# A change to a kernel

A Trainium2 kernel in raw Bass. Each change is traced through the code before it is run; then its result is given, and at the end why.

## The inputs

From the reference program:

~~~python
D_MODEL = 1024
BATCH = 1
SEQ = 256
DEPTH = 1
ATT_Q_HEADS = 8
ATT_KV_HEADS = 2
ATT_HEAD_DIM = 64
WINDOW = 128
ATT_BLOCK = 128
GLA_HEADS = 4
GLA_DK = 64
GLA_DV = 128
GLA_GATE_RANK = 16
GLA_GATE_NORMALIZER = 16.0
GLA_CHUNK = 64
N_EXPERTS = 32
TOP_K = 4
D_EXPERT = 1024
SWIGLU_LIMIT = 7.0
SWIGLU_ALPHA = 1.702
MOE_BLOCK = 128
NORM_EPS = 1e-6
ATT_WIDTH = ATT_Q_HEADS * ATT_HEAD_DIM
ATT_KV_WIDTH = ATT_KV_HEADS * ATT_HEAD_DIM
GLA_K_WIDTH = GLA_HEADS * GLA_DK
GLA_V_WIDTH = GLA_HEADS * GLA_DV
MIX_WIDTH = ATT_WIDTH + GLA_V_WIDTH
IN_SPLITS = (ATT_WIDTH, ATT_KV_WIDTH, ATT_KV_WIDTH, GLA_K_WIDTH, GLA_K_WIDTH, GLA_V_WIDTH, GLA_V_WIDTH, GLA_GATE_RANK)
IN_WIDTH = 2 * ATT_WIDTH + 2 * ATT_KV_WIDTH + 2 * GLA_K_WIDTH + 2 * GLA_V_WIDTH + GLA_GATE_RANK - ATT_WIDTH
D_FF = 2816
A_HEADS = 8
A_HEAD_DIM = 64
A_WIDTH = A_HEADS * A_HEAD_DIM
MOBA_BLOCK = 256
MOBA_TOPK = 3
Q_CHUNK = 64
G_GROUPS = 8
G_CHUNK = 128
G_WIDTH = 512
G_GROUP_DIM = G_WIDTH // G_GROUPS
def setup_inputs(seed=0):
    out = dict(first_inputs(seed))
    for name, value in second_inputs(seed + 1).items():
        if name != "x":
            out[name + "_2"] = value
    return out
def setup_inputs(seed=0):
    import zlib
    import numpy as np
    out = dict(_drawn_inputs(seed))
    spreads = {}
    factors = {'g_post_mix': 4.626,
     'g_post_ffn': 8.0,
     'g_gla_norm': 2.715,
     'sinks': 4.359,
     'b_router': 3.606,
     'b_mlp1': 7.807,
     'b_mlp2': 8.0,
     'ffn1_norm_2': 2.792,
     'mix_norm_2': 2.812,
     'gmlp_ln_g_2': 8.0,
     'gmlp_ln_b_2': 45.82,
     'gmlp_b_s_2': 3.798,
     'b_gate_2': 8.0,
     'ffn2_norm_2': 3.149}
    for name, (base, spread) in spreads.items():
        noise = np.random.default_rng([zlib.crc32(name.encode()), seed]).standard_normal(out[name].shape)
        drawn = base * np.exp(spread * noise) if base else spread * noise
        out[name] = __import__('jax').numpy.asarray(drawn.astype(out[name].dtype))
    for name, factor in factors.items():
        out[name] = (out[name] * factor).astype(out[name].dtype)
    return out
~~~

## The kernel

This version passes the check below. Parts that the changes do not touch are left out, as marked.

~~~python
from contextlib import ExitStack
import concourse.bass as bass
from concourse import mybir
F32 = mybir.dt.float32
F32R = mybir.dt.float32r
U32 = mybir.dt.uint32
I32 = mybir.dt.int32
ALU = mybir.AluOpType
ACT = mybir.ActivationFunctionType
AX = mybir.AxisListType
P = 128
S = 256
D = 1024
TT = S // P
KC = D // P
HALF = 512
EPS = 1e-6
NEG = -1e30
QH, KVH, HD = 8, 2, 64
GH, DK, DV, RANK = 4, 64, 128, 16
CH = 64
NCH = S // CH
E, TOPK = 32, 4
CAP = 64
MAXB = S // CAP
MAXOVER = S * TOPK // CAP
LIMIT, ALPHA = 7.0, 1.702
GATE_NORM = 16.0
FF = 2816
FB = FF // 256
GW, GG = 512, 8
SLOTS = 12
RAW, PAIRS = 4, 3
N_ADA = 6 * 4
N_MIX1 = N_ADA + 10 + 4
N_MOE = 12
C_MOE = N_MIX1
C_FFN1 = C_MOE + N_MOE * E
C_MIX2 = C_FFN1 + 3 * FB
C_FFN2 = C_MIX2 + 26
N_FFN = 3 * FB
def build(nc, a, out):
    ctx = ExitStack()
    with ctx:
        sb = lambda name, shape, dt=F32: ctx.enter_context(nc.sbuf_tensor(name, shape, dt))
        sem = lambda name: ctx.enter_context(nc.semaphore(name))
        PS = ctx.enter_context(nc.psum_tensor("PS", [P, 8, HALF], F32))
        X = sb("X", [P, TT, D])
        H = sb("H", [P, TT, D])
        HT = sb("HT", [P, KC, S])
        mod = sb("mod", [P, 6, D])
        gains = sb("gains", [P, 4, D])
        ss = sb("ss", [P, TT])
# ... lines 54 to 58 left out
        before = sb("before", [P, P])
# ... lines 60 to 67 left out
        with ExitStack() as first_block:
            ring = first_block.enter_context(nc.sbuf_tensor("ring", [P, SLOTS, 2048], F32))
            scr = first_block.enter_context(nc.sbuf_tensor("scr", [P, 9440], F32))
# ... lines 71 to 77 left out
        def cut(*shape, at, parts=P, of=None):
            n = 1
            for x in shape:
                n *= x
            v = (scr if of is None else of)[0:parts, at:at + n]
            if len(shape) == 1:
                return v
            names = "abcd"[:len(shape)]
            return v.rearrange(f"p ({' '.join(names)}) -> p {' '.join(names)}",
                               **{c: x for c, x in zip(names[1:], shape[1:])})
# ... lines 88 to 116 left out
        st = cut(3, 2, DV, at=7632)
# ... lines 118 to 121 left out
        PT = cut(2, HALF, at=6608)
# ... lines 123 to 147 left out
        G = cut(TT, E, at=392)
        Sel = cut(TT, E, at=456)
        oh = cut(TT, TOPK, E, at=520)
        rk = cut(TT, E, at=776)
        GT = cut(S, at=840)[0:E, :]
# ... lines 153 to 170 left out
        ys = gains[:, 0, 0:HALF]
# ... lines 172 to 175 left out
        weights_used = sem("weights_used")
        over_landed = [sem(f"over_landed{s}") for s in range(SLOTS)]
        over_used = sem("over_used")
# ... lines 179 to 189 left out
        x_ver = sem("x_ver")
        sq_ready = sem("sq_ready")
        var_ready = sem("var_ready")
        std_ready = sem("std_ready")
# ... lines 194 to 207 left out
        r_pe, r_dve, r_act = sem("r_pe"), sem("r_dve"), sem("r_act")
# ... lines 209 to 225 left out
                self.xs = sem(tag + "xs")
# ... lines 227 to 233 left out
                self.ys = sem(tag + "ys")
# ... lines 235 to 246 left out
        def landing(n):
            if n < C_FFN1:
                return landed[n % SLOTS], 16 * (n // SLOTS + 1)
            return landed2[(n - C_FFN1) % RAW], 16 * ((n - C_FFN1) // RAW + 1)
        two_rows = lambda w, j, c0=0: (slot_k2, w[:, 2 * j:2 * j + 2, c0:c0 + D])
        columns = lambda w, c0, n=256: (slot_k8, w[:, :, c0:c0 + n])
        def chunks_mix1():
            ada = lambda m: [two_rows(w_ada, j, m * D) for j in range(4)]
            win = [columns(w_in, 256 * c) for c in range(5)] + [columns(w_in, 2304, RANK)] + \
                [columns(w_in, 256 * c) for c in range(5, 9)]
            return ada(0) + ada(1) + win + ada(2) + ada(3) + ada(4) + ada(5) + \
                [two_rows(w_out, j) for j in range(4)]
        C_IN1, C_OUT1 = 8, N_MIX1 - 4
        ADA_CHUNK = (0, 4, 18, 22, 26, 30)
        ADA_BANKS = ((1, 2), (3, 5), (3, 2), (3, 2), (3, 2), (3, 0))
        def chunks_mix2():
            w_in2, w_g, w_o = kp(a["w_in_2"][0]), kp(a["w_gate_2"][0]), kp(a["w_out_2"][0])
            wa, wg = kp(a["w_branch_attn_2"][0]), kp(a["w_branch_gmlp_2"][0])
            gates = [(slot_k4, w_g[:, 4 * j:4 * j + 4, s * HALF:(s + 1) * HALF]) for s in range(4) for j in range(2)]
            return [columns(w_in2, 256 * c) for c in range(10)] + gates + \
                [two_rows(w, j) for w in (wa, wg) for j in range(2)] + [two_rows(w_o, j) for j in range(4)]
        C_GATE2, C_BR2, C_OUT2 = C_MIX2 + 10, C_MIX2 + 18, C_MIX2 + 22
        FFN_LOOPS, FFN_UNROLL = (FB - 1) // 4, 4
        FFN_TAIL = range(1 + FFN_LOOPS * FFN_UNROLL, FB)
# ... lines 271 to 274 left out
        def _(sp):
            def load(n, chunk):
                view, src = chunk
                if n >= C_FFN1:
                    sp.wait_ge(lo_ready, n - C_FFN1 + 1)
                elif n >= SLOTS:
                    sp.wait_ge(weights_used, n - SLOTS + 1)
                sp.dma_start(view(n)[:, :, 0:src.shape[2]], src).then_inc(landing(n)[0], 16)
            for n, c in enumerate(chunks_mix1()):
                load(n, c)
            def expert_chunk(e, j):
                if j < 8:
                    half, k = j // 4, j % 4
                    src = a["w_mlp1"][0, bass.ds(e, 1), 2 * k * P:(2 * k + 2) * P, half * D:(half + 1) * D]
                else:
                    k = j - 8
                    src = a["w_mlp2"][0, bass.ds(e, 1), 2 * k * P:(2 * k + 2) * P, :]
                return src.rearrange("e (k p) n -> p (e k) n", p=P)
            with sp.Fori(0, E) as e:
                for j in range(N_MOE):
                    n = C_MOE + j
                    sp.wait_ge(weights_used, e * N_MOE + (n - SLOTS + 1))
                    sp.dma_start(slot_k2(n), expert_chunk(e, j)).then_inc(landed[n % SLOTS], 16)
            sp.wait_ge(r_dve, R_LIST)
            n_over = sp.value_load(listi[0:1, 32:33], min_val=0, max_val=MAXOVER)
            with sp.If(n_over > 0):
                sp.wait_ge(weights_used, C_FFN1)
                sp.sem_inc(over_used, SLOTS)
                with sp.Fori(0, n_over) as i:
                    e = sp.value_load(listi[0:1, bass.ds(i, 1)], min_val=0, max_val=E - 1)
                    for j in range(N_MOE):
                        n = C_MOE + j
                        sp.wait_ge(over_used, i * N_MOE + (j + 1))
                        sp.dma_start(slot_k2(n), expert_chunk(e, j)).then_inc(over_landed[n % SLOTS], 16)
                sp.wait_ge(acc_done, 1)
            def ffn(c0, wg, wu, wd):
                def put(n, dst, src, i):
                    need = n - C_FFN1 + 1
                    sp.wait_ge(lo_ready, need if i is None else i * (3 * FFN_UNROLL) + need)
                    sp.dma_start(dst(n), src).then_inc(landing(n)[0], 16)
                def gate_up(b, i=None):
                    at = b * 256 if i is None else i * (256 * FFN_UNROLL) + b * 256
                    put(gate_chunk(c0, b), slot_k8, kp(wg)[:, :, bass.ds(at, 256)], i)
                    put(up_chunk(c0, b), slot_k8, kp(wu)[:, :, bass.ds(at, 256)], i)
                def down(b, i=None):
                    at = b * 256 if i is None else i * (256 * FFN_UNROLL) + b * 256
                    put(down_chunk(c0, b), slot_k2, kp(wd[bass.ds(at, 256), :]), i)
                gate_up(0)
                with sp.Fori(0, FFN_LOOPS) as i:
                    for b in range(1, 1 + FFN_UNROLL):
                        gate_up(b, i)
                        down(b - 1, i)
                for b in FFN_TAIL:
                    gate_up(b)
                    down(b - 1)
                down(FB - 1)
            sp.wait_ge(weights_used, C_FFN1)
            sp.sem_inc(lo_ready, RAW)
            ffn(C_FFN1, a["ffn1_w_gate_2"][0], a["ffn1_w_up_2"][0], a["ffn1_w_down_2"][0])
# ... lines 334 to 336 left out
            for t in range(TT):
                sp.wait_ge(x_ver, 5 * TT + t + 1)
                sp.dma_start(out[0, t * P:(t + 1) * P, :], H[:, t, :]).then_inc(stored, 16)
            sp.wait_ge(stored, 16 * TT)
        @block.gpsimd
        def _(pool):
            steps = [0]
            def step(ins):
                ins.then_inc(consts, 1)
                steps[0] += 1
# ... lines 347 to 361 left out
            def select(t, pattern, op, fill, base, cm):
                step(pool.affine_select(out=t, in_=t, compare_op=op, fill=fill, base=base,
                                        pattern=pattern, channel_multiplier=cm))
# ... lines 365 to 391 left out
            pool.dma_start(wsr, a["gmlp_w_s_2"][0].rearrange("g i j -> i g j")).then_inc(load_mix2, 16)
            pool.dma_start(bgate, row(a["b_gate_2"][0])).then_inc(load_mix2, 16)
            pool.dma_start(lng, row(a["gmlp_ln_g_2"][0])).then_inc(load_mix2, 16)
            pool.dma_start(lnb, row(a["gmlp_ln_b_2"][0])).then_inc(load_mix2, 16)
            pool.dma_start(bsT, a["gmlp_b_s_2"][0].rearrange("g i -> i g"),
                           allow_slow_non_contiguous=True).then_inc(load_mix2, 16)
            pool.wait_ge(load_mix2, 5 * 16)
            pool.affine_select(out=wsr, in_=wsr, compare_op=ALU.is_ge, fill=0.0, base=0,
                               pattern=[[0, GG], [-1, P]], channel_multiplier=1).then_inc(m2_pool, 1)
            pool.wait_ge(x_ver, 3 * TT)
            for m, g in ((3, "ffn2_norm_2"), (0, "final_norm_2")):
                src = a[g][0] if m == 3 else a[g]
                pool.dma_start(gains[:, m, :], row(src)).then_inc(load_gains3, 16)
        UNITS = [(0, 0, (0, 1, 2, 3)), (0, 1, (0, 1, 2, 3)),
                 (1, 0, (0, 1)), (1, 0, (2, 3)), (1, 1, (0, 1)), (1, 1, (2, 3))]
        NU = len(UNITS)
        SCB, TPB, OB = 4, 6, 2
        ATTN = [(qT, kT2, lambda b: b // 2, va, lambda b, par: (b // 2) * HD),
                (q2T, k2T, lambda b: b, v2, lambda b, par: (2 * b + par) * HD)]
        SCORES, PROBT = (sc, sc2), (PT, PT2)
        MASKS = ((causal0, window1), (causal0, causal1))
        @block.tensor
        def _(pe):
            def arrived(n):
                pe.wait_ge(*landing(n))
            def ada_part(m, bank):
                for j in range(4):
                    n = ADA_CHUNK[m] + j
                    arrived(n)
                    for k in range(2):
                        for h in range(2):
                            g = 32 * (2 * k + h)
                            mm = pe.matmul(PS[g:g + 32, bank, :], cb[:, 2 * j + k, :],
                                           slot_k2(n)[:, k, h * HALF:(h + 1) * HALF], start=(j == 0), stop=(j == 3))
                    mm.then_inc(weights_used, 1)
            def ada_sum(m, banks):
                pe.wait_ge(ada_sb, m + 1)
                for h in range(2):
                    pe.matmul(PS[:, banks[h], :], pick[:, h, :], apart, start=True, stop=True).then_inc(ada_ps, 1)
            def turn(stage):
                for t in range(TT):
                    pe.wait_ge(h_ready, TT * stage + t + 1)
                    for hf in range(2):
                        for k in range(4):
# ... lines 436 to 438 left out
                if stage < 2:
                    pe.wait_ge(turn_act, TT * (stage + 1))
                    pe.wait_ge(turn_dve, TT * (stage + 1))
                else:
                    pe.wait_ge(ht_lo, 2 * TT * (stage - 1))
            def cols_out(n, c0, M, bank, off):
                for k in range(KC):
                    mm = pe.matmul(PS[0:M, bank, off:off + S], slot_k8(n)[:, k, c0:c0 + M], HT[:, k, :],
                                   start=(k == 0), stop=(k == KC - 1))
                return mm
            def rows_out(n, c0, N, t, bank, off):
                for k in range(KC):
                    mm = pe.matmul(PS[:, bank, off:off + N], HT[:, k, t * P:(t + 1) * P],
                                   slot_k8(n)[:, k, c0:c0 + N], start=(k == 0), stop=(k == KC - 1))
                return mm
            def two_cols(n, bank):
                arrived(n)
                cols_out(n, 0, P, bank, 0)
                cols_out(n, P, P, bank, S).then_inc(weights_used, 1)
            def two_tiles(n, bank):
                arrived(n)
                rows_out(n, 0, S, 0, bank, 0)
                rows_out(n, 0, S, 1, bank, S).then_inc(weights_used, 1)
            def wide(n0, n_chunks, src, b0):
                for j in range(n_chunks):
                    arrived(n0 + j)
                    for k in range(2):
                        for t in range(TT):
                            for h in range(2):
                                mm = pe.matmul(PS[:, b0 + 2 * t + h, :], src[:, 2 * j + k, t * P:(t + 1) * P],
                                               slot_k2(n0 + j)[:, k, h * HALF:(h + 1) * HALF],
                                               start=(j == 0 and k == 0), stop=(j == n_chunks - 1 and k == 1))
                    mm.then_inc(weights_used, 1)
            def attention(z, fill):
                q, kk, kb, v, vc = ATTN[z]
                def scores(u):
                    n, par, blks = UNITS[u]
                    W = P * (n + 1)
                    if u >= 2:
                        pe.wait_ge(s_sc[z], u - 1)
                    for i, b in enumerate(blks):
                        mm = pe.matmul(PS[:, SCB + u % 2, i * W:(i + 1) * W],
                                       q[par * HD:(par + 1) * HD, b, n * P:(n + 1) * P],
                                       kk[par * HD:(par + 1) * HD, kb(b), 0:W], start=True, stop=True)
                    mm.then_inc(s_ps[z], 1)
                def turn_probs(u):
                    pe.wait_ge(s_p[z], u + 1)
                    if u >= 2:
                        pe.wait_ge(s_tev[z], u - 1)
                    for i in range(4):
                        mm = pe.transpose(PS[:, TPB + u % 2, i * P:(i + 1) * P],
                                          SCORES[z][:, u % 2, i * P:(i + 1) * P], ident[:])
                    mm.then_inc(s_tps[z], 1)
                def values(u):
                    n, par, blks = UNITS[u]
                    pe.wait_ge(s_tev[z], u + 1)
                    for i, b in enumerate(blks):
                        for kt in range(n + 1):
                            at = (i * (n + 1) + kt) * P
                            mm = pe.matmul(PS[par * HD:(par + 1) * HD, OB + b // 2, (b % 2) * S + n * P:(b % 2) * S + (n + 1) * P],
                                           v[:, kt, vc(b, par):vc(b, par) + HD], PROBT[z][:, u % 2, at:at + P],
                                           start=(kt == 0), stop=(kt == n))
                    mm.then_inc(s_o[z], 1)
# ... lines 502 to 611 left out
                for k in range(KC):
                    mm = pe.matmul(PS[:, 4, t * E:(t + 1) * E], HT[:, k, t * P:(t + 1) * P], wr[:, k, :],
                                   start=(k == 0), stop=(k == KC - 1))
            mm.then_inc(r_pe, 1)
            pe.wait_ge(r_dve, R_SEL)
            pe.matmul(PS[:, 5, 0:E], before[:], Sel[:, 0, :], start=True, stop=True)
            for at, second in ((E, before), (2 * E, ones)):
                pe.matmul(PS[:, 5, at:at + E], ones[:], Sel[:, 0, :], start=True, stop=False)
                pe.matmul(PS[:, 5, at:at + E], second[:], Sel[:, 1, :], start=False, stop=True)
            for t in range(TT):
                mm = pe.transpose(PS[0:E, 6, t * P:(t + 1) * P], G[:, t, :], ident[:])
            mm.then_inc(r_pe, 1)
            pe.wait_ge(r_dve, R_RANK)
            for t in range(TT):
                for h in range(2):
                    pe.matmul(PS[:, 2 * t + h, :], GT[:, t * P:(t + 1) * P], b2[:, h * HALF:(h + 1) * HALF],
                              start=True, stop=False, skip_group_check=True)
            def scatter(last=False):
                for t in range(TT):
                    for h in range(2):
                        mm = pe.matmul(PS[:, 2 * t + h, :], selgT[h * CAP:(h + 1) * CAP, t, :],
                                       ys[h * CAP:(h + 1) * CAP, :], start=False, stop=last, skip_group_check=True)
                return mm
            def expert_pass(s, i):
                def chunk(j):
                    n = C_MOE + j
                    pe.wait_ge(s.landed[n % SLOTS], i * 16 + 16 * (s.landed0[j] + 1))
                    return slot_k2(n)
                pe.wait_ge(s.sel, i + 1)
                for k in range(KC):
                    for t in range(TT):
                        mm = pe.matmul(PS[:, 7, k * CAP:(k + 1) * CAP], H[:, t, k * P:(k + 1) * P], sel[:, t, :],
                                       start=(t == 0), stop=(t == 1))
                mm.then_inc(s.gather, 1)
                pe.wait_ge(s.ys, i + 1)
                scatter()
                pe.wait_ge(s.xs, i + 1)
                for h in range(2):
                    for c in range(2):
                        bias = b1[:, h * D:(h + 1) * D].rearrange("e (f c) -> e c f", c=2)[:, c, :]
                        pe.matmul(PS[c * CAP:(c + 1) * CAP, 4 + h, :], eh, bias, start=True, stop=False)
                    for j in range(4):
                        w = chunk(4 * h + j).rearrange("p k (f c) -> p k c f", c=2)
                        for k in range(2):
                            for c in range(2):
                                mm = pe.matmul(PS[c * CAP:(c + 1) * CAP, 4 + h, :], xsT[:, 2 * j + k, :], w[:, k, c, :],
                                               start=False, stop=(j == 3 and k == 1))
                        mm.then_inc(s.used, 1)
                for t in range(TT):
                    mm = pe.transpose(PS[:, 7, t * P:(t + 1) * P], selg[:, t].rearrange("p a b -> p (a b)"), ident[:])
                mm.then_inc(s.selps, 1)
# ... lines 663 to 681 left out
            with pe.Fori(0, E) as i:
                expert_pass(main, i)
            pe.wait_ge(main.ys, E + 1)
            pe.wait_ge(r_dve, R_LIST)
            n_over = pe.value_load(listi[0:1, 32:33], min_val=0, max_val=MAXOVER)
            with pe.If(n_over > 0):
                with pe.Fori(0, n_over) as i:
                    expert_pass(over, i)
                pe.wait_ge(over.ys, n_over + 1)
            scatter(last=True).then_inc(acc_done, 1)
            def split(n, k, i=None):
                at = n - C_FFN1
                need = RAW + at + 1
                pe.wait_ge(lo_ready, need if i is None else i * (3 * FFN_UNROLL) + need)
                return [w[:, at % PAIRS, :].rearrange("p (k n) -> p k n", k=k) for w in (w_hi, w_lo)]
            def product(dst, stationary, moving, first=True, last=True):
                (k_n, s_hi, s_lo), (m_hi, m_lo) = stationary, moving
                for k in range(k_n):
                    for j, (x, y) in enumerate(((s_hi, m_hi), (s_hi, m_lo), (s_lo, m_hi))):
                        mm = pe.matmul(dst, x(k), y(k), start=(first and k == 0 and j == 0),
                                       stop=(last and k == k_n - 1 and j == 2))
                return mm
            def columns_split(n, bank, i=None):
                hi, lo = split(n, 8, i)
                for m in range(2):
                    cols = slice(m * P, (m + 1) * P)
                    mm = product(PS[:, bank, m * S:(m + 1) * S],
                                 (KC, lambda k: hi[:, k, cols], lambda k: lo[:, k, cols]),
                                 (lambda k: HT_hi[:, k, :], lambda k: HT_lo[:, k, :]))
                mm.then_inc(weights_used, 1)
            def rows_split(n, bank):
                hi, lo = split(n, 8)
                for t in range(TT):
                    toks = slice(t * P, (t + 1) * P)
                    mm = product(PS[:, bank, t * S:(t + 1) * S],
                                 (KC, lambda k: HT_hi[:, k, toks], lambda k: HT_lo[:, k, toks]),
                                 (lambda k: hi[:, k, :], lambda k: lo[:, k, :]))
                mm.then_inc(weights_used, 1)
            def gate_split(c):
                j = c % 2
                hi, lo = split(C_GATE2 + c, 4)
                for t in range(TT):
                    toks = slice(t * P, (t + 1) * P)
                    mm = product(PS[:, t, :], (4, lambda k: HT_hi[:, 4 * j + k, toks], lambda k: HT_lo[:, 4 * j + k, toks]),
                                 (lambda k: hi[:, k, :], lambda k: lo[:, k, :]), first=(j == 0), last=(j == 1))
                mm.then_inc(weights_used, 1)
            def wide_split(n0, n_chunks, src, b0):
                for j in range(n_chunks):
                    hi, lo = split(n0 + j, 2)
                    for k in range(2):
                        for t in range(TT):
                            x_hi, x_lo = [x[:, 2 * j + k, t * P:(t + 1) * P] for x in src]
                            for x, w in ((x_hi, hi), (x_hi, lo), (x_lo, hi)):
                                for h in range(2):
                                    mm = pe.matmul(PS[:, b0 + 2 * t + h, :], x, w[:, k, h * HALF:(h + 1) * HALF],
                                                   start=(j == 0 and k == 0 and x is x_hi and w is hi),
                                                   stop=(j == n_chunks - 1 and k == 1 and x is x_lo))
                    mm.then_inc(weights_used, 1)
            def ffn(c0, f):
                def gate_up(b, i=None):
                    for u, n in enumerate((gate_chunk(c0, b), up_chunk(c0, b))):
                        columns_split(n, 4 + 2 * (b % 2) + u, i)
                def down(b, i=None, last=False):
                    n = down_chunk(c0, b)
                    need = FB * f + b + 1
                    pe.wait_ge(ffn_a, need if i is None else i * FFN_UNROLL + need)
                    hi, lo = split(n, 2, i)
                    for m in range(2):
                        for t in range(TT):
                            for x, w in ((fa_hi, hi), (fa_hi, lo), (fa_lo, hi)):
                                for h in range(2):
                                    mm = pe.matmul(PS[:, 2 * t + h, :], x[:, b % 2, m, t * P:(t + 1) * P],
                                                   w[:, m, h * HALF:(h + 1) * HALF], start=False,
                                                   stop=(last and m == 1 and x is fa_lo), skip_group_check=True)
                    mm.then_inc(weights_used, 1)
                gate_up(0)
                zero_bank()
                with pe.Fori(0, FFN_LOOPS) as i:
                    for b in range(1, 1 + FFN_UNROLL):
                        gate_up(b, i)
                        down(b - 1, i)
                for b in FFN_TAIL:
                    gate_up(b)
                    down(b - 1)
                down(FB - 1, last=True)
            def zero_bank():
                for b in range(4):
                    pe.matmul(PS[:, b, :], zeros[0:1, 0:P], zeros[0:1, :], start=True, stop=False, skip_group_check=True)
# ... lines 770 to 781 left out
            def gates(c):
                if c >= 2 and c % 2 == 0:
                    pe.wait_ge(g2_dve, c // 2)
                gate_split(c)
# ... lines 786 to 811 left out
            turn(5)
            ffn(C_FFN2, 1)
        @block.scalar
        def _(act):
            count = [0]
            def link(ins):
                count[0] += 1
                ins.then_inc(act_step, 1)
                act.wait_ge(act_step, count[0])
            def norm(stage, src):
                for t in range(TT):
                    act.activation(H[:, t, :], src(t), ACT.Square, accum_out=ss[:, t:t + 1]).then_inc(sq_ready, 1)
                act.wait_ge(var_ready, stage + 1)
                act.activation(ss[:], ss[:], ACT.Sqrt).then_inc(std_ready, 1)
            def turned(stage):
                for t in range(TT):
                    act.wait_ge(turn_ps, 4 * stage + 2 * t + 1)
                    act.activation(HT[:, 0:4, t * P:(t + 1) * P], bank4(4 + 2 * t), ACT.Copy).then_inc(turn_act, 1)
            def turned_split(stage):
                for t in range(TT):
                    for hf in range(2):
                        act.wait_ge(turn_ps, 4 * stage + 2 * t + hf + 1)
                        act.activation(HT_hi[:, 4 * hf:4 * hf + 4, t * P:(t + 1) * P], bank4(4 + 2 * t + hf),
                                       ACT.Copy).then_inc(ht_hi, 1)
            def bank4(b):
                return PS[:, b, :].rearrange("p (k n) -> p k n", k=4)
            def bank2(b):
                return PS[:, b, :].rearrange("p (k n) -> p k n", k=2)
            def attention(z, dst, fill):
                def exps(u):
                    n, par, blks = UNITS[u]
                    W = P * (n + 1)
                    act.wait_ge(s_sc[z], u + 1)
                    if z == 0:
                        act.activation(am[:, u % 2, 3, 0:len(blks)], am[:, u % 2, 3, 0:len(blks)], ACT.Exp)
                    for i in range(len(blks)):
                        p = SCORES[z][:, u % 2, i * W:(i + 1) * W]
                        ins = act.activation(p, p, ACT.Exp, bias=am[:, u % 2, 1, i:i + 1], accum_out=am[:, u % 2, 2, i:i + 1])
                    ins.then_inc(s_exp[z], 1)
                def evac(u):
                    act.wait_ge(s_tps[z], u + 1)
                    if u >= 2:
                        act.wait_ge(s_o[z], u - 1)
                    act.activation(PROBT[z][:, u % 2, :], PS[:, TPB + u % 2, :], ACT.Copy).then_inc(s_tev[z], 1)
# ... lines 856 to 866 left out
            def ada(m, bank):
                act.wait_ge(weights_used, ADA_CHUNK[m] + 4)
                if m:
                    act.wait_ge(ada_ps, 2 * m)
                act.activation(apart, PS[:, bank, :], ACT.Copy).then_inc(ada_sb, 1)
# ... lines 872 to 885 left out
            def project(u):
                if u < 3:
                    return
                act.wait_ge(weights_used, C_IN1 + 4 + u)
                c = (u - 3) % 2
                if u in (3, 4):
                    act.activation(gv[:, :, c * S:(c + 1) * S], bank2(u % 2), ACT.Copy).then_inc(ev1_act, 1)
                elif u in (5, 6):
                    act.activation(gg[:, :, c * S:(c + 1) * S], bank2(u % 2), ACT.Silu).then_inc(ev1_act, 1)
# ... lines 895 to 923 left out
            ada(5, 3)
            act.wait_ge(gla_dve, G_VAR)
            act.activation(gst, gst, ACT.Sqrt).then_inc(gla_act, 1)
            act.wait_ge(gla_pe, 6)
            for b in range(2):
                act.activation(mixT[:, 4 + 2 * b:6 + 2 * b, :], bank2(6 + b), ACT.Copy).then_inc(gla_act, 1)
            psum_row = lambda t: PS[:, 2 * t:2 * t + 2, :].rearrange("p a b -> p (a b)")
            act.wait_ge(weights_used, N_MIX1)
            norm(1, psum_row)
            act.wait_ge(x_ver, TT)
            norm(2, lambda t: X[:, t, :])
            turned(1)
            act.wait_ge(r_dve, 1)
            for t in range(TT):
                ins = act.activation(gat[:, t, 0:TOPK], top8[:, t, 0:TOPK], ACT.Exp, bias=ssum[:, t:t + 1],
                                     accum_out=ssum[:, 2 + t:3 + t])
            ins.then_inc(r_act, 1)
            def expert_pass(s, i):
                def sigmoid(h):
                    act.wait_ge(s.xg[h], i + 1)
                    act.activation(sg, xg, ACT.Sigmoid, scale=ALPHA).then_inc(s.sg[h], 1)
                def hidden(h):
                    act.wait_ge(s.aps[h], i + 1)
                    off = 256 * (1 - h)
                    act.activation(aT[:, h].rearrange("p a b -> p (a b)"), PS[:, 7, off:off + 256], ACT.Copy).then_inc(s.at[h], 1)
                act.wait_ge(s.gather, i + 1)
                act.activation(xsT.rearrange("p a b -> p (a b)"), PS[:, 7, :], ACT.Copy).then_inc(s.xs, 1)
                sigmoid(0)
                act.wait_ge(s.selps, i + 1)
# ... lines 953 to 955 left out
                hidden(1)
                act.wait_ge(s.used, i * N_MOE + (s.used0 + N_MOE))
                act.activation(ys, PS[:, 6, :], ACT.Copy).then_inc(s.ys, 1)
            with act.Fori(0, E) as i:
                expert_pass(main, i)
            act.wait_ge(r_dve, R_LIST)
            n_over = act.value_load(listi[0:1, 32:33], min_val=0, max_val=MAXOVER)
            with act.If(n_over > 0):
# ... lines 964 to 968 left out
            def high(n, i=None):
                at = n - C_FFN1
                act.wait_ge(landed2[at % RAW], 16 * (at // RAW + 1) + (0 if i is None else i * (16 * 3 * FFN_UNROLL // RAW)))
                if at >= PAIRS:
                    used = n - PAIRS + 1
                    act.wait_ge(weights_used, used if i is None else i * (3 * FFN_UNROLL) + used)
                act.activation(w_hi[:, at % PAIRS, :], raw(n), ACT.Copy).then_inc(hi_ready, 1)
            def ffn(c0, f):
                def silu(b, i=None):
                    plus = lambda n, k: n if i is None else i * k + n
                    act.wait_ge(weights_used, plus(up_chunk(c0, b) + 1, 3 * FFN_UNROLL))
                    if FB * f + b:
                        act.wait_ge(ffn_a, plus(FB * f + b, FFN_UNROLL))
                    act.activation(fs, PS[:, 4 + 2 * (b % 2), :], ACT.Silu).then_inc(ffn_sg, 1)
                def block_of(b, i=None):
                    for n in range(3):
                        high(c0 + 3 * b + n, i)
                    silu(b, i)
                if f == 0:
                    high(c0 + 1)
                high(c0 + 2)
                silu(0)
                with act.Fori(0, FFN_LOOPS) as i:
                    for b in range(1, 1 + FFN_UNROLL):
                        block_of(b, i)
                for b in FFN_TAIL:
                    block_of(b)
            act.wait_ge(x_ver, 2 * TT)
            norm(4, lambda t: X[:, t, :])
            high(C_FFN1)
            turned_split(2)
            ffn(C_FFN1, 0)
            high(C_MIX2)
            high(C_MIX2 + 1)
            act.wait_ge(x_ver, 3 * TT)
            norm(5, lambda t: X[:, t, :])
            turned_split(3)
            for c in range(2, 10):
                high(C_MIX2 + c)
            for c in range(4):
                act.wait_ge(weights_used, C_MIX2 + 7 + c)
                dst = (zu, zv)[c // 2]
                act.activation(dst[:, :, (c % 2) * S:(c % 2 + 1) * S], bank2((6 + c) % 8),
                               ACT.Gelu_apprx_tanh).then_inc(ev2_act, 1)
                if c < 2:
# ... lines 1014 to 1016 left out
            act.wait_ge(m2_dve, 1)
            act.activation(lnv[:, :, 7], lnv[:, :, 7], ACT.Sqrt).then_inc(m2_act, 1)
            act.wait_ge(m2_pe, 1)
            for b in range(2):
# ... lines 1021 to 1028 left out
            for b in range(2):
                act.activation(gm_hi[:, 2 * b:2 * b + 2, :], bank2(4 + b), ACT.Copy).then_inc(m2_act, 1)
            high(C_OUT2)
            high(C_OUT2 + 1)
            turned_split(4)
            high(C_OUT2 + 2)
            high(C_OUT2 + 3)
            high(C_FFN2)
            high(C_FFN2 + 1)
            act.wait_ge(x_ver, 4 * TT)
            norm(6, lambda t: X[:, t, :])
            turned_split(5)
            ffn(C_FFN2, 1)
            act.wait_ge(x_ver, 5 * TT)
            norm(7, lambda t: X[:, t, :])
        @block.vector
        def _(dve):
            count = [0]
            def link(ins):
                count[0] += 1
                ins.then_inc(dve_step, 1)
                dve.wait_ge(dve_step, count[0])
            def bank4(b):
                return PS[:, b, :].rearrange("p (k n) -> p k n", k=4)
            def bank2(b):
                return PS[:, b, :].rearrange("p (k n) -> p k n", k=2)
            psum_row = lambda t: PS[:, 2 * t:2 * t + 2, :].rearrange("p a b -> p (a b)")
            def deviations(stage):
                dve.wait_ge(sq_ready, TT * (stage + 1))
                dve.tensor_scalar(ss[:], ss[:], 1.0 / D, EPS, ALU.mult, ALU.add).then_inc(var_ready, 1)
                dve.wait_ge(std_ready, stage + 1)
                link(dve.reciprocal(ss[:], ss[:]))
            def norm(stage, gain, shift=None, done=h_ready):
                deviations(stage)
                for t in range(TT):
                    ins = dve.scalar_tensor_tensor(out=H[:, t, :], in0=X[:, t, :], scalar=ss[:, t:t + 1], in1=gain,
                                                   op0=ALU.mult, op1=ALU.mult)
                    if shift is not None:
                        link(ins)
                        ins = dve.tensor_tensor(H[:, t, :], H[:, t, :], shift, ALU.add)
                    ins.then_inc(done, 1)
            def norm_add(stage, gain):
                deviations(stage)
                for t in range(TT):
                    link(dve.scalar_tensor_tensor(out=H[:, t, :], in0=psum_row(t), scalar=ss[:, t:t + 1], in1=gain,
                                                  op0=ALU.mult, op1=ALU.mult))
                    dve.tensor_tensor(X[:, t, :], X[:, t, :], H[:, t, :], ALU.add).then_inc(x_ver, 1)
            def add(scale):
                for t in range(TT):
                    dve.scalar_tensor_tensor(out=X[:, t, :], in0=psum_row(t), scalar=scale, in1=X[:, t, :],
                                             op0=ALU.mult, op1=ALU.add).then_inc(x_ver, 1)
            def turned(stage):
                for t in range(TT):
                    dve.wait_ge(turn_ps, 4 * stage + 2 * t + 2)
                    dve.tensor_copy(HT[:, 4:8, t * P:(t + 1) * P], bank4(5 + 2 * t)).then_inc(turn_dve, 1)
            def turned_split(stage):
                for t in range(TT):
                    for hf in range(2):
                        part = lambda T: T[:, 4 * hf:4 * hf + 4, t * P:(t + 1) * P]
                        dve.wait_ge(ht_hi, 2 * TT * (stage - 2) + 2 * t + hf + 1)
                        dve.tensor_tensor(part(HT_lo), bank4(4 + 2 * t + hf), part(HT_hi).bitcast(F32),
                                          ALU.subtract).then_inc(ht_lo, 1)
            def ada(m):
                for h in range(2):
                    dve.wait_ge(ada_ps, 2 * m + h + 1)
                    half = mod[:, m, h * HALF:(h + 1) * HALF]
                    dve.tensor_tensor(half, PS[:, ADA_BANKS[m][h], :], half, ALU.add).then_inc(ada_ev, 1)
# ... lines 1096 to 1113 left out
                def probs(u):
                    n, par, blks = UNITS[u]
                    W, nh = P * (n + 1), len(blks)
                    _, _, sm, sink, inv = [am[:, u % 2, x, 0:nh] for x in range(5)]
                    s3 = SCORES[z][:, u % 2, :].rearrange("p (i w) -> p i w", w=W)
                    dve.wait_ge(s_exp[z], u + 1)
                    if z == 0:
                        link(dve.tensor_tensor(sm, sm, sink, ALU.add))
                    link(dve.reciprocal(inv, sm))
                    dve.tensor_tensor(s3, s3, inv.unsqueeze(2).to_broadcast([P, nh, W]), ALU.mult).then_inc(s_p[z], 1)
# ... lines 1124 to 1155 left out
            def project(u):
                if u < 3:
                    dve.wait_ge(weights_used, C_IN1 + 4 + u)
                if u < 2:
                    dve.tensor_copy((gqT, gkT)[u], bank2(u)).then_inc(ev1_dve, 1)
                elif u == 2:
                    dve.tensor_copy(gaT, PS[0:RANK, 0, 0:S]).then_inc(ev1_dve, 1)
# ... lines 1163 to 1203 left out
            dve.wait_ge(gla_act, 6)
            dve.tensor_scalar(gst, gst, 1.0 / DV, EPS, ALU.mult, ALU.add).then_inc(gla_dve, 1)
            dve.wait_ge(gla_act, 7)
            link(dve.reciprocal(gst, gst))
# ... lines 1208 to 1232 left out
            link(ins)
            dve.tensor_scalar(ssum[:, 0:2], top8[:, :, 0], -1.0, None, ALU.mult).then_inc(r_dve, 1)
            for t in range(TT):
                ins = dve.max_index(idxu[:, t, :], top8[:, t, :], lg[:, t, :])
            link(ins)
            link(dve.tensor_copy(idxf, idxu[:]))
            dve.memset(G, 0.0)
            for t in range(TT):
                for k in range(TOPK):
                    ins = dve.tensor_scalar(oh[:, t, k, :], iota[:, 0:E], idxf[:, t, k:k + 1], None, ALU.is_equal)
            link(ins)
            dve.tensor_reduce(Sel, oh.rearrange("p t k e -> p t e k"), AX.X, ALU.add)
            dve.wait_ge(r_act, 1)
            link(dve.reciprocal(ssum[:, 4:6], ssum[:, 2:4]))
            for t in range(TT):
                ins = dve.tensor_scalar(gat[:, t, 0:TOPK], gat[:, t, 0:TOPK], ssum[:, 4 + t:5 + t], None, ALU.mult)
            link(ins)
            for k in range(TOPK):
                for t in range(TT):
                    ins = dve.scalar_tensor_tensor(out=G[:, t, :], in0=oh[:, t, k, :], scalar=gat[:, t, k:k + 1],
                                                   in1=G[:, t, :], op0=ALU.mult, op1=ALU.add)
                if k < TOPK - 1:
                    link(ins)
            ins.then_inc(r_dve, 1)
            dve.wait_ge(r_pe, 2)
            link(dve.scalar_tensor_tensor(out=rk, in0=PS[:, 5, 0:TT * E].rearrange("p (t e) -> p t e", t=TT),
# ... lines 1259 to 1262 left out
            dve.memset(selgT.rearrange("p a b -> p (a b)"), 0.0)
            dve.memset(ys, 0.0).then_inc(r_dve, 1)
            dve.wait_ge(r_dve, R_RANK)
            dve.sem_inc(main.ys, 1)
            row = lambda v: v[0:1]
# ... lines 1268 to 1280 left out
            link(dve.tensor_copy(listf[:, 32:33], row(cum)[:, E - 1:E]))
            dve.tensor_copy(listi[:, 0:33], listf[:, 0:33]).then_inc(r_dve, 1)
            def expert_pass(s, i, e, first):
                places = iota[:, first]
# ... lines 1285 to 1289 left out
                for h in range(2):
                    u = PS[:, 4 + h, :]
                    dve.wait_ge(s.used, i * N_MOE + (s.used0 + 4 * h + 4))
                    dve.tensor_scalar(xg, u[0:CAP], LIMIT, None, ALU.min).then_inc(s.xg[h], 1)
                    dve.tensor_scalar(xl, u[CAP:2 * CAP], LIMIT, -LIMIT, ALU.min, ALU.max).then_inc(s.dve, 1)
# ... lines 1295 to 1301 left out
                dve.wait_ge(s.selps, i + 1)
            dve.wait_ge(r_dve, R_LIST)
            with dve.Fori(0, E) as i:
                expert_pass(main, i, i, slice(0, CAP))
# ... lines 1306 to 1312 left out
            def low(n, i=None):
                at = n - C_FFN1
                dve.wait_ge(hi_ready, at + 1 if i is None else i * (3 * FFN_UNROLL) + (at + 1))
                dve.tensor_tensor(w_lo[:, at % PAIRS, :], raw(n), w_hi[:, at % PAIRS, :].bitcast(F32),
                                  ALU.subtract).then_inc(lo_ready, 1)
            def ffn(c0, f):
                def hidden(b, i=None):
                    plus = lambda n, k: n if i is None else i * k + n
                    hi, lo = [v[:, b % 2].rearrange("p a b -> p (a b)") for v in (fa_hi, fa_lo)]
                    dve.wait_ge(ffn_sg, plus(FB * f + b + 1, FFN_UNROLL))
                    dve.tensor_tensor(fa, fs, PS[:, 5 + 2 * (b % 2), :], ALU.mult).then_inc(ffn_step, 1)
                    dve.wait_ge(ffn_step, plus(2 * (FB * f + b) + 1, 2 * FFN_UNROLL))
                    dve.tensor_copy(hi, fa).then_inc(ffn_step, 1)
                    dve.wait_ge(ffn_step, plus(2 * (FB * f + b) + 2, 2 * FFN_UNROLL))
                    dve.tensor_tensor(lo, fa, hi.bitcast(F32), ALU.subtract).then_inc(ffn_a, 1)
                def block_of(b, i=None):
                    for n in range(3):
                        low(c0 + 3 * b + n, i)
                    hidden(b, i)
                if f == 0:
                    low(c0 + 1)
                low(c0 + 2)
                hidden(0)
                with dve.Fori(0, FFN_LOOPS) as i:
                    for b in range(1, 1 + FFN_UNROLL):
                        block_of(b, i)
                for b in FFN_TAIL:
                    block_of(b)
                if f == 0:
                    low(C_MIX2)
                    low(C_MIX2 + 1)
                dve.wait_ge(weights_used, c0 + N_FFN)
                add(0.5)
# ... lines 1346 to 1360 left out
            def gate(s):
                dve.wait_ge(weights_used, C_GATE2 + 2 * s + 2)
                b = bgate[:, s * HALF:(s + 1) * HALF].unsqueeze(1).to_broadcast([P, TT, HALF])
                dve.tensor_tensor(gt[s // 2][:, s % 2], PS[:, 0:2, :], b, ALU.add).then_inc(g2_dve, 1)
# ... lines 1365 to 1377 left out
            link(ins)
            dve.tensor_scalar(lnv[:, :, 7], lnv[:, :, 7], EPS, None, ALU.add).then_inc(m2_dve, 1)
            dve.wait_ge(m2_act, 1)
            link(dve.reciprocal(lnv[:, :, 7], lnv[:, :, 7]))
# ... lines 1382 to 1424 left out
            dve.wait_ge(load_gains3, 2 * 16)
            norm(6, gains[:, 3, :])
            turned_split(5)
            ffn(C_FFN2, 1)
            norm(7, gains[:, 0, :], done=x_ver)
    return nc
N_CONST = 23
G_QK, G_K2, G_AT, G_ST, G_VAR, G_OG = 2, 4, 5, 6, 7, 8
A_K2T, A_MIXT = 5, 9
R_SEL, R_RANK, R_LIST = 2, 3, 4
M2_LN, M2_GM = 2, 3
M2_WST, M2_GMT = 3, 5
_INS = ["x", "c", "w_ada", "b_ada", "g_pre_mix", "g_post_mix", "g_pre_ffn", "g_post_ffn", "w_in", "w_gla_gate_up",
        "b_gla_gate", "g_gla_norm", "sinks", "w_out", "w_router", "b_router", "w_mlp1", "b_mlp1", "w_mlp2", "b_mlp2",
        "ffn1_norm_2", "ffn1_w_gate_2", "ffn1_w_up_2", "ffn1_w_down_2", "mix_norm_2", "w_in_2", "gmlp_ln_g_2",
        "gmlp_ln_b_2", "gmlp_w_s_2", "gmlp_b_s_2", "w_branch_attn_2", "w_branch_gmlp_2", "w_gate_2", "b_gate_2",
        "w_out_2", "ffn2_norm_2", "ffn2_w_gate_2", "ffn2_w_up_2", "ffn2_w_down_2", "final_norm_2"]
def kernel(**inputs):
    import numpy as np
# ... lines 1444 to 1447 left out
    for name in _INS:
        v = np.ascontiguousarray(inputs[name])
        arrays[f"in_{name}"] = v
        aps[name] = nc.dram_tensor(f"in_{name}", v.shape, mybir.dt.from_np(v.dtype), kind="ExternalInput").ap()
    out = nc.dram_tensor("out_0", (1, S, D), F32, kind="ExternalOutput").ap()
# ... lines 1453 to 1456 left out
~~~

## The check

Each version is built for the chip and then run in the instruction-level simulator with its race detector on. The run must end, and the outputs must be finite and agree with the reference within bounds. A version can fail by a data race, a semaphore race, a deadlock, NaN or inf, wrong values, a read of memory that it has not written, or a refusal by the build. The simulator fills memory that was never written with NaN and refuses most reads of bytes that still belong to an earlier tile.

## Change 1, to the kernel above

~~~diff
--- before.py
+++ after.py
@@ -298,8 +298,6 @@
             sp.wait_ge(r_dve, R_LIST)
             n_over = sp.value_load(listi[0:1, 32:33], min_val=0, max_val=MAXOVER)
             with sp.If(n_over > 0):
-                sp.wait_ge(weights_used, C_FFN1)
-                sp.sem_inc(over_used, SLOTS)
                 with sp.Fori(0, n_over) as i:
                     e = sp.value_load(listi[0:1, bass.ds(i, 1)], min_val=0, max_val=E - 1)
                     for j in range(N_MOE):
@@ -398,6 +396,9 @@
             pool.wait_ge(load_mix2, 5 * 16)
             pool.affine_select(out=wsr, in_=wsr, compare_op=ALU.is_ge, fill=0.0, base=0,
                                pattern=[[0, GG], [-1, P]], channel_multiplier=1).then_inc(m2_pool, 1)
+            for j in range(N_MOE):
+                pool.wait_ge(weights_used, C_FFN1 - N_MOE + j + 1)
+                pool.sem_inc(over_used, 1)
             pool.wait_ge(x_ver, 3 * TT)
             for m, g in ((3, "ffn2_norm_2"), (0, "final_norm_2")):
                 src = a[g][0] if m == 3 else a[g]
@@ -618,6 +619,7 @@
             for at, second in ((E, before), (2 * E, ones)):
                 pe.matmul(PS[:, 5, at:at + E], ones[:], Sel[:, 0, :], start=True, stop=False)
                 pe.matmul(PS[:, 5, at:at + E], second[:], Sel[:, 1, :], start=False, stop=True)
+            pe.wait_ge(r_dve, R_G)
             for t in range(TT):
                 mm = pe.transpose(PS[0:E, 6, t * P:(t + 1) * P], G[:, t, :], ident[:])
             mm.then_inc(r_pe, 1)
@@ -643,13 +645,15 @@
                         mm = pe.matmul(PS[:, 7, k * CAP:(k + 1) * CAP], H[:, t, k * P:(k + 1) * P], sel[:, t, :],
                                        start=(t == 0), stop=(t == 1))
                 mm.then_inc(s.gather, 1)
-                pe.wait_ge(s.ys, i + 1)
-                scatter()
-                pe.wait_ge(s.xs, i + 1)
                 for h in range(2):
                     for c in range(2):
                         bias = b1[:, h * D:(h + 1) * D].rearrange("e (f c) -> e c f", c=2)[:, c, :]
                         pe.matmul(PS[c * CAP:(c + 1) * CAP, 4 + h, :], eh, bias, start=True, stop=False)
+                    if h == 0:
+                        pe.wait_ge(s.xs, i + 1)
+                    else:
+                        pe.wait_ge(s.ys, i + 1)
+                        scatter()
                     for j in range(4):
                         w = chunk(4 * h + j).rearrange("p k (f c) -> p k c f", c=2)
                         for k in range(2):
@@ -818,11 +822,13 @@
                 count[0] += 1
                 ins.then_inc(act_step, 1)
                 act.wait_ge(act_step, count[0])
-            def norm(stage, src):
-                for t in range(TT):
+            def norm(stage, src, version=None):
+                for t in range(TT):
+                    if version is not None:
+                        act.wait_ge(x_ver, TT * version + t + 1)
                     act.activation(H[:, t, :], src(t), ACT.Square, accum_out=ss[:, t:t + 1]).then_inc(sq_ready, 1)
-                act.wait_ge(var_ready, stage + 1)
-                act.activation(ss[:], ss[:], ACT.Sqrt).then_inc(std_ready, 1)
+                    act.wait_ge(var_ready, TT * stage + t + 1)
+                    act.activation(ss[:, t:t + 1], ss[:, t:t + 1], ACT.Sqrt).then_inc(std_ready, 1)
             def turned(stage):
                 for t in range(TT):
                     act.wait_ge(turn_ps, 4 * stage + 2 * t + 1)
@@ -930,8 +936,7 @@
             psum_row = lambda t: PS[:, 2 * t:2 * t + 2, :].rearrange("p a b -> p (a b)")
             act.wait_ge(weights_used, N_MIX1)
             norm(1, psum_row)
-            act.wait_ge(x_ver, TT)
-            norm(2, lambda t: X[:, t, :])
+            norm(2, lambda t: X[:, t, :], 0)
             turned(1)
             act.wait_ge(r_dve, 1)
             for t in range(TT):
@@ -993,15 +998,13 @@
                         block_of(b, i)
                 for b in FFN_TAIL:
                     block_of(b)
-            act.wait_ge(x_ver, 2 * TT)
-            norm(4, lambda t: X[:, t, :])
+            norm(4, lambda t: X[:, t, :], 1)
             high(C_FFN1)
             turned_split(2)
             ffn(C_FFN1, 0)
             high(C_MIX2)
             high(C_MIX2 + 1)
-            act.wait_ge(x_ver, 3 * TT)
-            norm(5, lambda t: X[:, t, :])
+            norm(5, lambda t: X[:, t, :], 2)
             turned_split(3)
             for c in range(2, 10):
                 high(C_MIX2 + c)
@@ -1035,12 +1038,10 @@
             high(C_OUT2 + 3)
             high(C_FFN2)
             high(C_FFN2 + 1)
-            act.wait_ge(x_ver, 4 * TT)
-            norm(6, lambda t: X[:, t, :])
+            norm(6, lambda t: X[:, t, :], 3)
             turned_split(5)
             ffn(C_FFN2, 1)
-            act.wait_ge(x_ver, 5 * TT)
-            norm(7, lambda t: X[:, t, :])
+            norm(7, lambda t: X[:, t, :], 4)
         @block.vector
         def _(dve):
             count = [0]
@@ -1053,14 +1054,15 @@
             def bank2(b):
                 return PS[:, b, :].rearrange("p (k n) -> p k n", k=2)
             psum_row = lambda t: PS[:, 2 * t:2 * t + 2, :].rearrange("p a b -> p (a b)")
-            def deviations(stage):
-                dve.wait_ge(sq_ready, TT * (stage + 1))
-                dve.tensor_scalar(ss[:], ss[:], 1.0 / D, EPS, ALU.mult, ALU.add).then_inc(var_ready, 1)
-                dve.wait_ge(std_ready, stage + 1)
-                link(dve.reciprocal(ss[:], ss[:]))
+            def deviation(stage, t):
+                st = ss[:, t:t + 1]
+                dve.wait_ge(sq_ready, TT * stage + t + 1)
+                dve.tensor_scalar(st, st, 1.0 / D, EPS, ALU.mult, ALU.add).then_inc(var_ready, 1)
+                dve.wait_ge(std_ready, TT * stage + t + 1)
+                link(dve.reciprocal(st, st))
             def norm(stage, gain, shift=None, done=h_ready):
-                deviations(stage)
-                for t in range(TT):
+                for t in range(TT):
+                    deviation(stage, t)
                     ins = dve.scalar_tensor_tensor(out=H[:, t, :], in0=X[:, t, :], scalar=ss[:, t:t + 1], in1=gain,
                                                    op0=ALU.mult, op1=ALU.mult)
                     if shift is not None:
@@ -1068,8 +1070,8 @@
                         ins = dve.tensor_tensor(H[:, t, :], H[:, t, :], shift, ALU.add)
                     ins.then_inc(done, 1)
             def norm_add(stage, gain):
-                deviations(stage)
-                for t in range(TT):
+                for t in range(TT):
+                    deviation(stage, t)
                     link(dve.scalar_tensor_tensor(out=H[:, t, :], in0=psum_row(t), scalar=ss[:, t:t + 1], in1=gain,
                                                   op0=ALU.mult, op1=ALU.mult))
                     dve.tensor_tensor(X[:, t, :], X[:, t, :], H[:, t, :], ALU.add).then_inc(x_ver, 1)
@@ -1241,7 +1243,7 @@
                 for k in range(TOPK):
                     ins = dve.tensor_scalar(oh[:, t, k, :], iota[:, 0:E], idxf[:, t, k:k + 1], None, ALU.is_equal)
             link(ins)
-            dve.tensor_reduce(Sel, oh.rearrange("p t k e -> p t e k"), AX.X, ALU.add)
+            dve.tensor_reduce(Sel, oh.rearrange("p t k e -> p t e k"), AX.X, ALU.add).then_inc(r_dve, 1)
             dve.wait_ge(r_act, 1)
             link(dve.reciprocal(ssum[:, 4:6], ssum[:, 2:4]))
             for t in range(TT):
@@ -1431,7 +1433,7 @@
 N_CONST = 23
 G_QK, G_K2, G_AT, G_ST, G_VAR, G_OG = 2, 4, 5, 6, 7, 8
 A_K2T, A_MIXT = 5, 9
-R_SEL, R_RANK, R_LIST = 2, 3, 4
+R_SEL, R_G, R_RANK, R_LIST = 2, 3, 4, 5
 M2_LN, M2_GM = 2, 3
 M2_WST, M2_GMT = 3, 5
 _INS = ["x", "c", "w_ada", "b_ada", "g_pre_mix", "g_post_mix", "g_pre_ffn", "g_post_ffn", "w_in", "w_gla_gate_up",
~~~

### Trace

1. Hunks in order.
 - SP: the `weights_used >= C_FFN1` wait and `sem_inc(over_used, SLOTS)` are removed.
 - Pool: twelve `weights_used` waits, each followed by `sem_inc(over_used, 1)`, are added after the `wsr` select.
 - PE router: a wait on `R_G` is added before the transposes of `G` into bank 6.
 - PE `expert_pass`: the `s.xs` wait, the `s.ys` wait and `scatter()` move into the `h` loop.
 - ACT `norm`: `sq_ready`, `var_ready`, `std_ready` and `ss` are handled per token tile, with an optional `x_ver` wait. Five callers use it.
 - DVE: `deviations` becomes `deviation(stage, t)`, used in `norm` and `norm_add`.
 - DVE: the `Sel` reduce increments `r_dve`.
 - Constants: `R_SEL, R_G, R_RANK, R_LIST = 2, 3, 4, 5`.

2. Do the router counts agree? DVE increments `r_dve` after the negated maximum (1), `Sel` (2), the last `G` product (3), the `ys` memset (4) and `listi` (5). PE reads `Sel` after 2 and `G` after 3; ACT still waits for 1. `GT` and `b2` follow `R_RANK`, now 4. Bank 5 was last read in `turned(1)`, which PE awaited through `turn_dve`. Every moved read has its producer.

3. Can the per-tile norm stall?
 - Stage 0, t=0: ACT raises `sq_ready` to 1. DVE waits for 1, writes `ss[:,0]` and raises `var_ready` to 1. ACT takes the root, `std_ready` becomes 1, and DVE takes a linked reciprocal.
 - Tile 1 uses 2 everywhere, stage 2 uses 5 and 6, and stage 7 uses 15 and 16.
 - ACT may square tile 1 while DVE finishes tile 0. The bytes of `ss` and `H` differ, and for `psum_row` ACT reads banks 2-3 against DVE on banks 0-1.

4. Are the `x_ver` values right? Version 0 gives 1, 2; version 1 gives 3, 4; version 4 gives 9, 10. `norm_add` raises `x_ver` on the instruction that reads `H[:,t]`, after the linked use of `ss[:,t]`. Stage 2 can therefore overwrite that tile's `H` and `ss` while stage 1 is still on tile 1. The final norm raises `x_ver` to 11 and 12, as SP's store expects. Some stage 0 and stage 3 callers are left out; `version=None` keeps their call form valid.

5. Does the moved `scatter` read or overwrite early? `selgT` is rebuilt from this pass's `selps` transposes, which PE issues after the whole `h` loop, so the old copy survives. ACT rewrites `ys` only after twelve `s.used` increments, which include four for `h == 1` after the scatter. The `s.ys` wait still precedes the scatter and the later use of bank 6. The first trip needs `main.ys >= 1`, which DVE supplies after the memset.

6. Is bank 4 free for the bias matmuls that now precede the `s.xs` wait? DVE reads it in the previous pass to make the hidden activations. Part of that return path through `aps` and `at` is left out. In the printed ACT order, however, the earlier `hidden(1)` and the `ys` copy precede the next `xs`. The scatter touches banks 0-3 and does not clear bank 5's bias group: as the Trainium skill's page on PSUM states, `first_mm` clears bits only in its own bank and quadrants. No failure is visible here.

7. Are the ring slots safe? The last main pass uses chunk j at `weights_used = C_FFN1 - 12 + j + 1`, exactly Pool's wait. SP refills that chunk's slot after `over_used >= j + 1`. Pool's first increment thus releases slot j=0 and its twelfth releases j=11, and `over_landed` is separate from `landed`. On values alone, data reuse is protected.

8. Who else increments `over_used`? In the overflow pass PE executes `mm.then_inc(s.used, 1)`. SP's wait `over_used >= i * N_MOE + (j + 1)` needs those increments from i=1 on, so the `over` instance must use this semaphore. Its constructor is left out, but SP's formula and the old `SLOTS` credit fix that role, with twelve credits before PE's counts. Before the change, SP added all twelve before issuing any overflow DMA. PE's first increment needed such a DMA to land, so it came after all the credits.

9. Is that order preserved? Suppose Pool has made one increment.
 - SP passes `over_used >= 1` and loads chunk 0.
 - PE finishes main, bringing `weights_used` to `C_FFN1`. It enters overflow, finds chunk 0 landed, uses it and increments `over_used`.
 - Pool's increments 2 to 12 depend only on `weights_used`. PE waits for none of them before its first overflow increment.

 The engines run independently and synchronise only through semaphores, as the Trainium skill's architecture overview says. SP's wait for 2 can therefore be met by Pool 1 + Pool 2, or by Pool 1 + PE 1.

10. Does a later wait remove the ambiguity? The middle case, j=5, needs 6: six from Pool, or five from Pool and one from PE. The last case, j=11, needs 12: twelve from Pool, or eleven and one. DVE's corresponding wait for its first half needs credit 12 plus 4, or 16; Pool 8 with PE 8 also gives 16. The slots would already be free in such mixtures, because PE has left main, so stale weights do not follow. The increments nevertheless remain unordered, and the wait does not identify its producer.

11. Could Pool reach its loop too late? It first loads `wsr`, `bgate`, `lng`, `lnb` and `bsT`. The preceding waits and the placement of these buffers are left out. If Pool had to wait there for the MoE result, an overflow would deadlock: SP waits for Pool, PE for SP, and the result for PE. The printed lines do not establish that wait.

12. Does the path execute? It runs only with `n_over > 0`, that is, when an expert receives more than 64 of the 256 tokens. The input draws are not fully printed, so this stays open. With zero overflow the added credits are unused.

13. The norm, router and scatter changes close on their waits. The strongest fault is the mixture of Pool and PE increments on `over_used`, which removes the old order of credit before reuse. A semaphore race is the forecast. A hidden Pool wait would give a hang instead, and an input without overflow would leave room for a pass.

Verdict before the run: it fails with a semaphore race (chance of passing: 35 in 100).

### Result

The version failed with a semaphore race.

~~~text
SemaphoreRace: PE (I-1478) increments semaphore 125:over_used from 12 to 13 and is not ordered after SP (I-6341)'s wait for it >= 2, which can be met by Pool (I-706) (incremented it to 2) and also by this update: on hardware the wait may pass after either.
~~~

## Trying a fix

Steps 8 and 9 found it: SP's `over_used >= 2`, met by Pool's I-706, is unordered with PE's I-1478, from 12 to 13. PE must wait for all `SLOTS` credits before its overflow loop; this keeps Pool's per-slot release.

~~~diff
--- before.py
+++ after.py
@@ -690,4 +690,5 @@
             n_over = pe.value_load(listi[0:1, 32:33], min_val=0, max_val=MAXOVER)
             with pe.If(n_over > 0):
+                pe.wait_ge(over_used, SLOTS)
                 with pe.Fori(0, n_over) as i:
                     expert_pass(over, i)
~~~

With the wait, every PE increment of `over_used` follows Pool's twelve, so it follows all increments that SP's first-pass waits count; later waits count Pool's twelve plus PE's in order. Pool's credits need only main-pass `weights_used`, and the message shows the count already at 12, so a deadlock is unlikely. The risk left is a later fault that this stop hid, in the overflow pass or the per-tile norms of stages 3 to 7, parts of which are left out. Chance of passing: 86 in 100.

The patched version passed the check.

The run confirms that PE's wait for `SLOTS` closes the race, with no deadlock and no later fault; the patched version was not run on a chip. The wait makes the missing order and keeps Pool's credits. "Pool's credits need only main-pass `weights_used`" leaves out the waits that Pool meets before its loop: the one on `load_mix2` is printed, others may be left out. That no deadlock follows from them rests on the run. "PE must wait for all `SLOTS` credits before its overflow loop" is too strict: just before its first overflow increment is enough. Given up is overlap of PE's first overflow gather and bias matmuls with outstanding credits.

## Why change 1 failed

The rule comes from the check and its message: an increment that a wait did not count, but that could meet it in place of a counted one, must be ordered after that wait or after the increments that the wait counted. PE's increment to 13 was ordered after neither for SP's wait for 2. In the first kernel SP issued all twelve credits before any overflow DMA, and PE increments only after such a DMA lands.

Probably only the checker objects: Pool gives at most 12, so a later SP wait for `12 + j + 1` still needs j + 1 from PE, which by then has left main. If so, the patch supplies the order that the check asks for, but prevents no wrong result on a chip.

The trace in hindsight. The cause was reached: steps 8 to 10 decided it, and they hold.

Recounted: `r_dve` 1 to 5, `x_ver` 11 and 12 at the store, and Pool's thresholds.

Step 6 does not close its question. The bias matmuls now precede the `s.xs` wait, so what comes before the next `xs` does not guard bank 4; PE's own unprinted waits likely do, and the patched version keeps this order.

Step 10's 16 rests on the unprinted `used0`.

Step 12's doubt is settled: the overflow path ran. Step 11's hang did not occur, and the patched version, which keeps Pool's loop where it was, ran to its end.

To carry over. When credits for a counting semaphore move to another engine, check each wait that counts credits: an increment by the regular producer that the wait does not count, but that could meet it in place of a credit, must be ordered after the wait or after the credits it counts. Ordering all credits before that producer's first increment is one way. Otherwise a wait can be met by a mixture, even where the totals keep the data safe.
